# A change to a kernel

A Trainium2 kernel in raw Bass. Each change is traced through the code before it is run; then its result is given, and at the end why.

## The inputs

From the reference program:

~~~python
D_MODEL = 1024
BATCH = 1
SEQ = 512
DEPTH = 1
DEC_BATCH = 8
DEC_SEQ = 8
PAST_LEN = 2048
PAGE_SIZE = 128
HEAD_DIM = 64
SCALE = HEAD_DIM ** -0.5
BLOCK = 128
STEPS = 128
POOL_WINDOWS = (2, 4, 8, 16)
POOL_GROUPS = len(POOL_WINDOWS)
POOL_CH = 128
POOL_WIDTH = POOL_GROUPS * POOL_CH
POOL_OUT = D_MODEL // POOL_GROUPS
POOL_STATE = max(POOL_WINDOWS) - 1
DIL_GROUPS = ((STEPS * 1, 1), (STEPS * 4, 4), (STEPS * 16, 16))
N_DIL = len(DIL_GROUPS)
DIL_HEADS = 4
DIL_WIDTH = N_DIL * DIL_HEADS * HEAD_DIM
DIL_OUT = DIL_HEADS * HEAD_DIM
SWA_WINDOW = STEPS
SWA_HEADS = 8
SWA_KV_HEADS = 2
SWA_GROUP = SWA_HEADS // SWA_KV_HEADS
N_BUCKETS = 32
MAX_DISTANCE = 2048
N_ATTN_HEADS = N_DIL * DIL_HEADS + SWA_HEADS
N_EXPERTS = 64
TOP_K = 8
EXPERT_FF = 256
SHARED_FF = 256
ROUTED_SCALE = 2.5
MOE_BLOCK = 128
EPS = 1e-6
IN_WIDTH = sum(IN_SPLITS)
kernel_name = 'hybrid_pool_dilated_swa_moe_step'
~~~

The reference program's inputs, by name, type and shape:

~~~text
x_prompt: float32 [1, 512, 1024]
x_sample: float32 [8, 8, 1024]
cache_b1: float32 [1, 8, 128, 2, 4, 64]
cache_b2: float32 [1, 8, 512, 2, 4, 64]
cache_b3: float32 [1, 8, 2048, 2, 4, 64]
cache_c: float32 [1, 8, 128, 2, 2, 64]
state_pool: float32 [1, 8, 15, 512]
c_prompt: float32 [1, 1024]
c_sample: float32 [8, 1024]
rel_bias: float32 [32, 20]
w_ada: float32 [1, 1024, 6144]
b_ada: float32 [1, 6144]
g_pre_mix: float32 [1, 1024]
g_post_mix: float32 [1, 1024]
g_pre_ffn: float32 [1, 1024]
g_post_ffn: float32 [1, 1024]
w_in: float32 [1, 1024, 6656]
pool_w: float32 [1, 4, 128, 256]
pool_scale: float32 [1, 1024]
w_b_up: float32 [1, 256, 1024]
w_c_up: float32 [1, 512, 1024]
sinks: float32 [1, 8]
w_out: float32 [1, 1024, 1024]
w_router: float32 [1, 1024, 64]
router_bias: float32 [1, 64]
we_gate: float32 [1, 64, 1024, 256]
we_up: float32 [1, 64, 1024, 256]
we_down: float32 [1, 64, 256, 1024]
ws_gate: float32 [1, 1024, 256]
ws_up: float32 [1, 1024, 256]
ws_down: float32 [1, 256, 1024]
~~~

## The kernel

This version passes the check below. Parts that the changes do not touch are left out, as marked.

~~~python
from contextlib import ExitStack
import numpy as np
import concourse.bass as bass
from concourse import mybir
F32 = mybir.dt.float32
I32 = mybir.dt.int32
U32 = mybir.dt.uint32
ACT = mybir.ActivationFunctionType
ALU = mybir.AluOpType
AX = mybir.AxisListType.X
P = 128
D = 1024
KD = D // P
SEQ = 512
NB, NT = 8, 8
NS = NB * NT
TOK = SEQ + NS
PT_ = SEQ // P
TILES = PT_ + 1
HD = 64
SCALE = HD ** -0.5
POOLW = (2, 4, 8, 16)
PSTATE = 15
GATE0 = 3584
NE, TOPK, FF = 64, 8, 256
RSCALE = 2.5
EPS = 1e-6
MASK = -1e30
NBLK = (TOK * TOPK + NE * (P - 1)) // P // 2 * 2 + 2
CACHE = (128, 512, 2048)
BINS = 33
GW = 384
NK = 136
SK = P + NS
def parts(t):
    return P if t < PT_ else NS
def toks(t):
    return slice(t * P, t * P + parts(t))
def plan():
    fills = []
    ring = {"set": list(range(8)), "n": 0}
    def fill(key, who, bank=None):
        if bank is None:
            bank = ring["set"][ring["n"] % len(ring["set"])]
            ring["n"] += 1
        fills.append((key, who, bank))
# ... lines 47 to 121 left out
    for m in range(KD):
        for h in range(2):
            for what in ("ga", "gb", "gc"):
                fill((what, m, h), "A")
            for what in ("oa", "ob", "oc"):
                fill((what, m, h), "D")
    def routed(t):
        fill(("h2T", t, 0), "A")
        fill(("h2T", t, 1), "D")
        fill(("rt", t), "A")
    def shared_down(t):
        fill(("saT", t), "A")
        fill(("sy", t, 0), "A")
        fill(("sy", t, 1), "A")
# ... lines 136 to 156 left out
UNITS = ([(k, t, p) for k in (1, 2) for t in range(4) for p in range(2)]
         + [(0, t, p) for t in range(4) for p in range(2)]
         + [("C", t, p) for t in range(4) for p in range(4)])
LAGT, LAGO = 2, 3
NKF = 54
COMBINE_AT = 27
def heads(unit):
    kind, _, p = unit
    return [2 * p, 2 * p + 1] if kind == "C" else [p, p + 2]
def key_blocks(unit):
    kind, t, _ = unit
    if kind in (1, 2):
        return [(t, 0)]
    return ([(t - 1, 0)] if t else []) + [(t, P)]
def head_cols(unit):
    return P if unit[0] in (1, 2) else 2 * P
def after_unit(u):
    if u < 0 or u >= len(UNITS):
        return []
    out = []
    kind, t, p = UNITS[u]
    if kind == "C" and p == 3:
        out.append(("ocT", t))
    if u == COMBINE_AT + 3:
        out += [("bT", t) for t in range(PT_)]
    return out
def key_fills():
    blocks = [("C", b, 0, 0) for b in range(NB)]
    blocks += [(0, b, 0, p) for b in range(NB) for p in range(2)]
    blocks += [(1, b, r, p) for b in range(NB) for r in range(4) for p in range(2)]
    blocks += [(2, b, r, p) for b in range(NB) for r in range(8) for p in range(2)]
    return [blocks[4 * n:4 * n + 4] for n in range(NKF)]
def loads():
# ... lines 190 to 192 left out
    for kv in "KV":
        for key in [("c0", 0), ("c1", 0), ("c1", 1)] + [("c2", q) for q in range(4)]:
            out.append(((kv,) + key, n % 4))
            n += 1
    out.append((("wc",), 0))
    for m in range(KD):
        out.append((("gate", m), 1 + m % 3))
    out += [(("wout", 0), 0), (("wout", 1), 1), (("wsgu",), 2), (("wsd",), 3)]
    return out
SLOT = 4096
A_HT = 4 * SLOT
A_QT = A_HT + KD * TOK
A_KT = A_QT + 10 * TOK
A_KTM = A_KT + 7 * TOK
A_VTM = A_KTM + TILES * 896
A_ZT = A_VTM + TILES * 896
A_BT = A_ZT + 4 * TOK
A_OCT = A_BT + 2 * TOK
A_SC = A_OCT + 4 * TOK
ARENA = 52480
UE = 16 + SEQ + NB * (PSTATE + NT)
def consts():
    def bucket(d):
        n = np.asarray(d, np.int64)
        log = np.log(np.maximum(n, 1) / 16) / np.log(2048 / 16)
        return np.where(n < 16, n, np.minimum(16 + (log * 16).astype(np.int64), 31))
# ... lines 219 to 254 left out
def build(nc, x_prompt, x_sample, cache_b1, cache_b2, cache_b3, cache_c, state_pool, c_prompt, c_sample,
# ... lines 256 to 259 left out
    PLAN = plan()
    INDEX = {key: n for n, (key, _, _) in enumerate(PLAN)}
    RANK = {}
    for n, (key, who, _) in enumerate(PLAN):
        RANK[key] = sum(1 for k in PLAN[:n] if k[1] == who)
    LOADS = loads()
    KEYS = key_fills()
    caches = (cache_b1, cache_b2, cache_b3)
    outs_p, outs_s = (b1_p, b2_p, b3_p), (b1_s, b2_s, b3_s)
    with ExitStack() as ctx:
        def sem(name):
            return ctx.enter_context(nc.semaphore(name))
        def sb(name, shape, dt=F32):
            return ctx.enter_context(nc.sbuf_tensor(name, shape, dt))
        arena = sb("arena", [P, ARENA])
        def at(off, *dims):
            n = int(np.prod(dims))
            v = arena[:, off:off + n]
            if len(dims) == 2:
                v = v.rearrange("p (a b) -> p a b", b=dims[1])
            if len(dims) == 3:
                v = v.rearrange("p (a b c) -> p a b c", b=dims[1], c=dims[2])
            return v
# ... lines 283 to 302 left out
        psb = [ctx.enter_context(nc.psum_tensor(f"bank{n}", [P, 512], F32))[:, :] for n in range(8)]
# ... lines 304 to 307 left out
        toep = nc.dram_tensor("toep", [20, P, GW], F32, kind="Internal").ap()
        sbias = nc.dram_tensor("sbias", [20, NT, NK], F32, kind="Internal").ap()
        mods = nc.dram_tensor("mods", [9, 6, D], F32, kind="Internal").ap()
        fold = nc.dram_tensor("fold", [2, SEQ, 264], F32, kind="Internal").ap()
        h2rows = nc.dram_tensor("h2rows", [TOK, D], F32, kind="Internal").ap()
        yacc = nc.dram_tensor("yacc", [TOK + P, D], F32, kind="Internal").ap()
        slot = [at(n * SLOT, SLOT) for n in range(4)]
# ... lines 315 to 363 left out
        gsig = at(A_KTM, 6, 288)
        msum = at(A_KTM + 6 * 288, 4, 288)
        A_H2 = 24576
        A_W1 = A_QT
        h2T = at(A_HT, KD, TOK)
        mixed = at(A_H2 + 4608, TILES, D)
        ysh = mixed
        x1 = at(A_H2 + 9728, TILES, D)
        A_M = A_H2 + 14848
# ... lines 373 to 376 left out
        A_R = A_M + 9 * D
# ... lines 378 to 384 left out
        starts = at(A_R + 1408, 4, NE)
        top8 = at(A_R + 1664, TILES, TOPK)
        idxf = at(A_R + 1704, TILES, TOPK)
        rowk = at(A_R + 1744, TILES, TOPK)
        slotf = at(A_R + 1784, TILES, TOPK)
        blkf = at(A_R + 1824, TILES, TOPK)
        rowi = arena[:, A_R + 1864:A_R + 1904].bitcast(U32)
        sloti = arena[:, A_R + 1904:A_R + 1944].bitcast(I32)
        idxu = arena[:, A_R + 1944:A_R + 1984].bitcast(U32)
        rowtok = arena[:, A_R + 1984:A_R + 1984 + NBLK + 2].bitcast(U32)
        bexpf = at(A_R + 2104, 8)
        topm = [at(A_W1 + 6144 + 512 * t, TOPK, NE) for t in range(PT_)] + [at(7168, TOPK, NE)]
        prod = at(A_M + 2560, TOPK * NE)
        ohslot = at(A_M + 3072, TOPK, P)
        ohblk = at(A_M + 4096, 2, TOPK * NBLK)
        sgat = at(6144, 3, 256)
        saT = at(6912, 2, P)
        wexp = [at(n * A_W1, 6144) for n in range(2)]
        xg = at(A_M, 2, D)
        xT = at(A_M + 2048, 2, D)
        act3 = at(A_M + 4096, 6, FF)
        aT = at(A_M + 5632, 2, FF)
        yb = at(A_M + 6144, 2, D)
        g2mod = at(8 * D, 2, D)
# ... lines 409 to 441 left out
        wgu_in = [sem("wgu_in0"), sem("wgu_in1")]
        wd_in = [sem("wd_in0"), sem("wd_in1")]
# ... lines 444 to 446 left out
        t_done, xt_act, xt_dve, gu_done, e_ready, a_ready, at_done, at_ready, d_done, y_act, y_dve = (
            sem(n) for n in ("t_done", "xt_act", "xt_dve", "gu_done", "e_ready", "a_ready", "at_done",
                             "at_ready", "d_done", "y_act", "y_dve"))
# ... lines 450 to 453 left out
        def wait_fill(eng, key):
            eng.wait_ge(fills_done, INDEX[key] + 1)
            return psb[PLAN[INDEX[key]][2]]
        def wait_emptied(eng, key):
            eng.wait_ge(emptied[PLAN[INDEX[key]][1]], RANK[key] + 1)
        def bank_for(pe, key):
            n = INDEX[key]
            bank = PLAN[n][2]
            for m in range(n - 1, -1, -1):
                if PLAN[m][2] == bank:
                    wait_emptied(pe, PLAN[m][0])
                    break
            return psb[bank]
        def slot_of(key):
            return next(s for k, s in LOADS if k == key)
        def pieces(key):
            n = {"ada": 1, "in": 1, "wc": 1, "gate": 3, "wout": 1, "wsgu": 2, "wsd": 2}.get(key[0])
            if n is None:
                n = {"c0": 2, "c1": 4, "c2": 2}[key[1]]
            return n
        def slot_total(key):
            s = slot_of(key)
            total = 0
            for k, q in LOADS:
                if q == s:
                    total += 16 * pieces(k)
                if k == key:
                    return total
        def wait_load(eng, key):
            eng.wait_ge(slot_in[slot_of(key)], slot_total(key))
            return slot[slot_of(key)]
        LAST = {("ada", g): ("ada", g) for g in range(12)}
# ... lines 486 to 496 left out
        VORD = [("c0", 0), ("c1", 0), ("c1", 1), ("c2", 0), ("c2", 1), ("c2", 2), ("c2", 3)]
        COPY_AT = [("k", 0, 0), ("k", 2, 0), ("v", 0, 0), ("v", 2, 0), ("S", 4), ("S", 16), ("ga", 1, 0), ("ga", 4, 0)]
        U_OUTS = 2
        COPIES = 5 * NB
        KV_OUTS = 2 * (4 * 2 + 2 + 4)
# ... lines 502 to 507 left out
        blocki = at(A_R + 2240, 3, P).bitcast(I32)
# ... lines 509 to 511 left out
        def _(sp):
            def load(key):
                s = slot_of(key)
                before = None
# ... lines 516 to 603 left out
            def sample_rows(q):
                return bass.AP(tensor=mods.tensor, offset=(6 + q) * D, ap=[[6 * D, NB], [0, NT], [1, D]])
            def spread(to, rows, done):
                for n, q in enumerate(rows):
                    sp.dma_start(to[:, 2 * n, :], mods[0:1, q, :].broadcast_to([P, D])).then_inc(done, 16)
                    sp.dma_start(to[0:NS, 2 * n + 1, :], sample_rows(q)).then_inc(done, 16)
# ... lines 610 to 682 left out
            for key in kload[3:]:
                load(key)
            for key, _ in LOADS:
                if key[0] == "V":
                    load(key)
            sp.wait_ge(fills_done, INDEX[("SnC",)] + 1)
            sp.dma_start(wb, w_b_up[0].rearrange("(k p) n -> p k n", p=P)).then_inc(merge_in, 16)
            sp.dma_start(pw, pool_w[0].rearrange("g c o -> c g o")).then_inc(merge_in, 16)
            for m in range(3):
                load(("gate", m))
            load(("wc",))
            sp.dma_start(x1[:, 0:PT_, :], x_prompt[0].rearrange("(t p) d -> p t d", p=P)).then_inc(xres_in, 16)
            sp.dma_start(x1[0:NS, PT_, :], x_sample.rearrange("b t d -> (b t) d")).then_inc(xres_in, 16)
            for m in range(3, KD):
                load(("gate", m))
            load(("wout", 1))
            load(("wsd",))
            load(("wout", 0))
            sp.wait_ge(mix_ready, 2 * KD)
            sp.wait_ge(mods_out, 32)
            spread(gmod, (2,), gmod_in)
            spread(modf, (4, 3), modf_in)
            sp.dma_start(const2, const[:, P:3 * P].rearrange("p (a b) -> p a b", b=P)).then_inc(moe_in, 16)
            sp.dma_start(rbias, router_bias.broadcast_to([P, NE])).then_inc(moe_in, 16)
            load(("wsgu",))
            for t in range(TILES):
                n = parts(t)
# ... lines 710 to 713 left out
            def expert_weights(j, e, done):
                if done is not None:
                    sp.wait_ge(gu_done, done)
                sp.dma_start(wexp[j][:, 0:2048],
                             we_gate[0, e].rearrange("a (p k) n -> p (a k n)", k=KD)).then_inc(wgu_in[j], 16)
                sp.dma_start(wexp[j][:, 2048:4096],
                             we_up[0, e].rearrange("a (p k) n -> p (a k n)", k=KD)).then_inc(wgu_in[j], 16)
                if done is not None:
                    sp.wait_ge(d_done, done)
                sp.dma_start(wexp[j][:, 4096:6144],
                             we_down[0, e].rearrange("a (p k) n -> p (a k n)", k=2)).then_inc(wd_in[j], 16)
            for j in range(2):
                expert_weights(j, slice(j, j + 1), None)
# ... lines 727 to 735 left out
            n_pairs = sp.value_load(pairs[0:1, 0:1], min_val=1, max_val=NBLK // 2)
            sp.wait_ge(d_done, 2 * n_pairs + 2)
            sp.dma_start(g2mod[:, 0, :], mods[0:1, 5, :].broadcast_to([P, D])).then_inc(g2_in, 16)
            sp.dma_start(g2mod[0:NS, 1, :], sample_rows(5)).then_inc(g2_in, 16)
# ... lines 740 to 755 left out
        def _(pool):
            steps = [0]
            def link(ins):
                steps[0] += 1
                ins.then_inc(pool_step, 1)
                pool.wait_ge(pool_step, steps[0])
# ... lines 762 to 829 left out
            with pool.Fori(0, n_pairs) as i:
                for j in range(2):
                    pool.wait_ge(t_done, 2 * i + j + 3)
                    pool.tensor_copy(icol[:, j:j + 1], rowtok[:, bass.ds(2 * i + j + 2, 1)]).then_inc(icol_ready, 1)
                    pool.wait_ge(icol_ready, 2 * i + j + 3)
                    pool.sem_inc(gather_ticks, 1)
# ... lines 836 to 838 left out
                for j in range(2):
                    pool.tensor_copy(scol[:, j:j + 1], addrow[:, bass.ds(2 * i + j, 1)]).then_inc(cols_ready, 1)
                    pool.tensor_copy(wcol[:, j:j + 1], wtab[:, bass.ds(2 * i + j, 1)]).then_inc(cols_ready, 1)
                pool.wait_ge(cols_ready, 4 * i + 4)
                for j in range(2):
# ... lines 844 to 851 left out
        def _(act):
            steps = [0]
            def link(ins):
                steps[0] += 1
                ins.then_inc(act_step, 1)
                act.wait_ge(act_step, steps[0])
            def empty(key, out, pick=lambda b: b):
                bank = wait_fill(act, key)
                act.activation(out, pick(bank), ACT.Copy).then_inc(emptied["A"], 1)
            act.wait_ge(crow_in, 32)
            act.activation(crow[0:9, D:2 * D], crow[0:9, 0:D], ACT.Exp, scale=-1.0).then_inc(c_exp, 1)
            act.wait_ge(x_in, 32)
            act.wait_ge(ubuf_ready, 1)
# ... lines 865 to 876 left out
            for t in range(TILES + 1):
                if t < TILES:
# ... lines 879 to 881 left out
                    act.activation(hbuf[0:r, t % 2, :], xall[0:r, t, :], ACT.Copy,
                                   scale=stat[0:r, 0, t:t + 1]).then_inc(xn_ready, 1)
                if t >= 1:
                    u = t - 1
# ... lines 886 to 921 left out
            for s in range(len(UNITS) + LAGO):
# ... lines 923 to 942 left out
                if s - LAGO == COMBINE_AT:
                    act.wait_ge(cm_ready, 1)
                    act.activation(cmb[:, 1:4, :], cmb[:, 1:4, :], ACT.Exp).then_inc(ce_ready, 1)
                for key in after_unit(s - LAGO):
                    if key[0] == "ocT":
# ... lines 948 to 978 left out
            for m in range(KD):
                for h in range(2):
                    n = 2 * m + h
                    for j, what in enumerate(("ga", "gb", "gc")):
# ... lines 983 to 985 left out
                        act.activation(gsig[:, 3 * h + j, :], bank[:, 0:288], ACT.Exp,
                                       scale=-1.0).then_inc(emptied["A"], 1)
            def norm_tile(n, t, src):
                r = parts(t)
                k = 2 * t + n
                act.wait_ge(ssq_ready, TILES + k - 1)
                act.activation(junk2[0:r, :], src[0:r, t, :], ACT.Square,
                               accum_out=stat[0:r, n, t:t + 1]).then_inc(ssq_ready, 1)
                act.wait_ge(ms_ready, k + 1)
                act.activation(stat[0:r, n, t:t + 1], stat[0:r, n, t:t + 1], ACT.Sqrt).then_inc(root_ready, 1)
            def routed(t):
                r = parts(t)
                empty(("h2T", t, 0), h2T[:, 0:4, toks(t)],
                      lambda b: b[:, 0:4 * r].rearrange("p (k n) -> p k n", k=4))
                bank = wait_fill(act, ("rt", t))
                act.activation(scores[0:r, t, :], bank[0:r, 0:NE], ACT.Exp, scale=-1.0).then_inc(emptied["A"], 1)
            for t in range(TILES):
                r = parts(t)
                empty(("mix", t, 0), mixed[0:r, t, 0:512], lambda b: b[0:r, :])
                wait_emptied(act, ("mix", t, 0))
                wait_emptied(act, ("mix", t, 1))
                norm_tile(1, t, mixed)
                act.wait_ge(x1_ready, t + 1)
                norm_tile(2, t, x1)
                act.wait_ge(rn_ready, 2 * t + 3)
                if t >= 2:
                    wait_fill(act, ("h2T", t - 2, 1))
                    act.wait_ge(h2_out, 16 * (t - 1))
                act.activation(hbuf2[0:r, t % 2, :], x1[0:r, t, :], ACT.Copy,
                               scale=stat[0:r, 2, t:t + 1]).then_inc(xn_ready, 1)
                if t >= 2:
                    routed(t - 2)
            def shared_rest(t):
                r = parts(t)
                empty(("saT", t), saT[:, :, 0:r], lambda b: b[:, 0:2 * r].rearrange("p (k n) -> p k n", k=2))
                for h in range(2):
                    empty(("sy", t, h), ysh[0:r, t, 512 * h:512 * h + 512], lambda b: b[0:r, :])
            def shared_in(t):
                r = parts(t)
                bank = wait_fill(act, ("sgu", t))
                if t >= 1:
                    act.wait_ge(sact_ready, t)
                act.activation(sgat[0:r, 0, :], bank[0:r, 0:FF], ACT.Exp, scale=-1.0)
                act.activation(sgat[0:r, 1, :], bank[0:r, 0:FF], ACT.Copy)
                act.activation(sgat[0:r, 2, :], bank[0:r, FF:2 * FF], ACT.Copy).then_inc(emptied["A"], 1)
            routed(TILES - 2)
            shared_in(0)
            routed(TILES - 1)
            for t in range(1, TILES):
                shared_in(t)
                shared_rest(t - 1)
            shared_rest(TILES - 1)
            act.wait_ge(tables_ready, 1)
            n_pairs = act.value_load(pairs[0:1, 0:1], min_val=1, max_val=NBLK // 2)
            with act.Fori(0, n_pairs) as i:
                for j in range(2):
                    act.wait_ge(t_done, 2 * i + j + 3)
                    act.activation(xT[:, j, 0:512], psb[2 * j][:, :], ACT.Copy).then_inc(xt_act, 1)
                for j in range(2):
                    act.wait_ge(gu_done, 2 * i + j + 3)
                    act.activation(act3[:, 3 * j, :], psb[4 + j][:, 0:FF], ACT.Exp, scale=-1.0).then_inc(e_ready, 1)
                for j in range(2):
                    act.wait_ge(at_done, 2 * i + j + 1)
                    act.activation(aT[:, j, :], psb[j][:, 0:2 * P], ACT.Copy).then_inc(at_ready, 1)
                    act.wait_ge(added, 2 * i + j + 1)
                    act.wait_ge(d_done, 2 * i + j + 3)
                    act.wait_ge(cols_ready, 4 * i + 2 * j + 2)
                    act.activation(yb[:, j, 0:512], psb[6 if j == 0 else 2][:, :], ACT.Copy,
                                   scale=wcol[:, j:j + 1]).then_inc(y_act, 1)
            for t in range(TILES):
                r = parts(t)
                act.wait_ge(f_in[t], 16)
                act.activation(junk2[0:r, :], ysh[0:r, t, :], ACT.Square,
# ... lines 1059 to 1062 left out
        def _(dve):
            steps = [0]
            def link(ins):
                steps[0] += 1
                ins.then_inc(dve_step, 1)
                dve.wait_ge(dve_step, steps[0])
            def empty(key, out, pick=lambda b: b):
                bank = wait_fill(dve, key)
                dve.tensor_copy(out, pick(bank)).then_inc(emptied["D"], 1)
# ... lines 1072 to 1082 left out
            def ada_group(g):
                bank = wait_fill(dve, ("ada", g))
                v = ada[0:9, 512 * g:512 * g + 512]
                dve.tensor_tensor(v, bank[0:9, :], v, ALU.add).then_inc(emptied["D"], 1)
            def ada_row(q, gain, plus, mark):
                v = ada[0:9, q * D:(q + 1) * D]
                wait_emptied(dve, ("ada", 2 * q + 1))
                ins = dve.scalar_tensor_tensor(v, v, plus, gains[0:9, gain * D:(gain + 1) * D], ALU.add, ALU.mult)
                if mark:
                    ins.then_inc(mods_rows, 1)
            def norm_root(st, sums, roots):
                dve.wait_ge(ssq_ready, sums)
                dve.tensor_scalar(st, st, 1.0 / D, EPS, ALU.mult, ALU.add).then_inc(ms_ready, 1)
                dve.wait_ge(root_ready, roots)
                dve.reciprocal(st, st).then_inc(rn_ready, 1)
                dve.wait_ge(rn_ready, roots)
# ... lines 1099 to 1135 left out
                dve.tensor_copy(us[:, c, :, PSTATE:], new.rearrange("p (b t) -> p b t", b=NB)).then_inc(emptied["D"], 1)
# ... lines 1137 to 1155 left out
                dve.tensor_copy(vTM[:, t, 768:896], bank[:, 128:256]).then_inc(emptied["D"], 1)
# ... lines 1157 to 1218 left out
                    def view(x):
                        return x.rearrange("p (h c) -> p h c", h=2)[:, :, lo:]
# ... lines 1221 to 1321 left out
                    dve.tensor_tensor(msum[:, 1, :], bank[:, 0:288], gs[:, 1, :], ALU.mult).then_inc(emptied["D"], 1)
                    bank = wait_fill(dve, ("oc", m, h))
                    dve.tensor_tensor(msum[:, 2, :], bank[:, 0:288], gs[:, 2, :], ALU.mult).then_inc(emptied["D"], 1)
                    wait_emptied(dve, ("oc", m, h))
                    link(dve.tensor_tensor(msum[:, 3, :], msum[:, 0, :], msum[:, 1, :], ALU.add))
                    dve.tensor_tensor(mixT[:, m, 288 * h:288 * h + 288], msum[:, 3, :], msum[:, 2, :],
                                      ALU.add).then_inc(mix_ready, 1)
            iota = const2[:, 1, :]
            def routed(t):
                r = parts(t)
                empty(("h2T", t, 1), h2T[:, 4:8, toks(t)],
                      lambda b: b[:, 0:4 * r].rearrange("p (k n) -> p k n", k=4))
                if t == 0:
                    dve.wait_ge(moe_in, 32)
                    dve.memset(ones, 1.0)
                sc, se = scores[0:r, t, :], sel[0:r, t, :]
                wait_emptied(dve, ("rt", t))
                link(dve.tensor_scalar(sc, sc, 1.0, None, ALU.add))
                link(dve.reciprocal(sc, sc))
                link(dve.tensor_tensor(se, sc, rbias[0:r, :], ALU.add))
                link(dve.max(top8[0:r, t, :], se))
                link(dve.max_index(idxu[0:r, TOPK * t:TOPK * t + TOPK], top8[0:r, t, :], se))
                link(dve.tensor_copy(idxf[0:r, t, :], idxu[0:r, TOPK * t:TOPK * t + TOPK]))
                tm = topm[t][0:r]
                link(dve.tensor_tensor(tm, iota[0:r, 0:NE].unsqueeze(1).broadcast_to([r, TOPK, NE]),
                                       idxf[0:r, t, :].unsqueeze(2).broadcast_to([r, TOPK, NE]), ALU.is_equal))
                dve.tensor_reduce(maskt[0:r, t, :], tm.rearrange("p k e -> p e k"), AX, ALU.add).then_inc(masks_ready, 1)
            for t in range(TILES):
                r, s = parts(t), t // PT_
                empty(("mix", t, 1), mixed[0:r, t, 512:1024], lambda b: b[0:r, :])
                norm_root(stat[0:r, 1, t:t + 1], TILES + 2 * t + 1, 2 * t + 2)
                if t == 0:
                    dve.wait_ge(gmod_in, 16 * 2)
                    dve.wait_ge(xres_in, 32)
# ... lines 1356 to 1366 left out
            def shared_act(t):
                r = parts(t)
                wait_emptied(dve, ("sgu", t))
                e, g, u = (sgat[0:r, n, :] for n in range(3))
                link(dve.tensor_scalar(e, e, 1.0, None, ALU.add))
                link(dve.reciprocal(e, e))
                link(dve.tensor_tensor(g, g, e, ALU.mult))
                if t >= 1:
                    wait_fill(dve, ("saT", t - 1))
                dve.tensor_tensor(sact[0:r, :], g, u, ALU.mult).then_inc(sact_ready, 1)
            routed(TILES - 2)
            shared_act(0)
            routed(TILES - 1)
            shared_act(1)
            total, nblk, ends, r0 = (starts[:, n, :] for n in range(4))
# ... lines 1382 to 1392 left out
                dve.tensor_tensor(sel[0:r, t, :], bank[0:r, 0:NE], r0[0:r, :], ALU.add).then_inc(emptied["D"], 1)
# ... lines 1394 to 1447 left out
            dve.tensor_copy(addrow, addf).then_inc(emptied["D"], 1)
# ... lines 1449 to 1453 left out
            with dve.Fori(0, n_pairs) as i:
                for j in range(2):
                    dve.wait_ge(t_done, 2 * i + j + 3)
                    dve.tensor_copy(xT[:, j, 512:1024], psb[2 * j + 1][:, :]).then_inc(xt_dve, 1)
                for j in range(2):
                    e, g, a = (act3[:, 3 * j + n, :] for n in range(3))
                    dve.wait_ge(e_ready, 2 * i + j + 1)
                    dve.tensor_scalar(e, e, 1.0, None, ALU.add).then_inc(dve_loop, 1)
                    dve.wait_ge(dve_loop, 6 * i + 3 * j + 1)
                    dve.reciprocal(e, e).then_inc(dve_loop, 1)
                    dve.wait_ge(dve_loop, 6 * i + 3 * j + 2)
                    dve.tensor_tensor(g, psb[4 + j][:, 0:FF], e, ALU.mult).then_inc(dve_loop, 1)
                    dve.wait_ge(dve_loop, 6 * i + 3 * j + 3)
                    dve.tensor_tensor(a, psb[4 + j][:, FF:2 * FF], g, ALU.mult).then_inc(a_ready, 1)
                for j in range(2):
                    dve.wait_ge(added, 2 * i + j + 1)
                    dve.wait_ge(d_done, 2 * i + j + 3)
                    dve.wait_ge(cols_ready, 4 * i + 2 * j + 2)
                    dve.tensor_scalar(yb[:, j, 512:1024], psb[7 if j == 0 else 3][:, :], wcol[:, j:j + 1], None,
# ... lines 1473 to 1486 left out
        def _(pe):
            def close(ins):
                ins.then_inc(fills_done, 1)
            def mm(out, lhsT, rhs, first, last):
                return pe.matmul(out, lhsT, rhs, start=first, stop=last)
            pe.wait_ge(consts_in, 48)
# ... lines 1493 to 1497 left out
            def ada_group(g):
                bank = bank_for(pe, ("ada", g))
                w = wait_load(pe, ("ada", g))
                if g == 0:
                    wait_emptied(pe, ("cT",))
                for k in range(KD):
                    ins = mm(bank[0:9, :], cT[:, k, :], w[:, 512 * k:512 * k + 512], k == 0, k == KD - 1)
                close(ins)
            def transposed_rows(key, t, src):
                r = parts(t)
                for h in range(2):
                    bank = bank_for(pe, (key, t, h))
                    for k in range(4):
                        ins = pe.transpose(bank[:, k * r:(k + 1) * r], src[0:r, 4 * h + k:D:KD], ident[0:r, 0:r])
                    close(ins)
# ... lines 1513 to 1536 left out
            def by_channel(key, w, col):
                for h in range(2):
                    bank = bank_for(pe, key + (h,))
                    for k in range(KD):
                        ins = mm(bank[:, 0:288], w[:, 512 * k + col:512 * k + col + P],
                                 hT[:, k, 288 * h:288 * h + 288], k == 0, k == KD - 1)
                    close(ins)
            def by_token(key, w, col, t, folded):
                bank = bank_for(pe, key)
                r = parts(t)
                for k in range(KD):
                    x = hT[:, k, t:SEQ:4] if folded and t < PT_ else hT[:, k, toks(t)]
                    ins = mm(bank[0:r, 0:256], x, w[:, 512 * k + col:512 * k + col + 256], k == 0, k == KD - 1)
                close(ins)
# ... lines 1551 to 1671 left out
            def cached(kv, kind, b, r, p):
                if kind == "C":
                    return slot[slot_of((kv, "c0", 0))][:, 128 * b:128 * b + 128]
                if kind == 0:
                    c = 1024 + 256 * b + 128 * p
                    return slot[slot_of((kv, "c0", 0))][:, c:c + 128]
                if kind == 1:
                    c = 1024 * (b % 4) + 256 * r + 128 * p
                    return slot[slot_of((kv, "c1", b // 4))][:, c:c + 128]
                c = 2048 * (b % 2) + 256 * r + 128 * p
                return slot[slot_of((kv, "c2", b // 2))][:, c:c + 128]
            def load_of(kv, kind, b):
                return (kv, "c0", 0) if kind in ("C", 0) else (kv, "c1", b // 4) if kind == 1 else (kv, "c2", b // 2)
            def row_cols(x, kind, b, r):
                if kind == "C":
                    return x[:, 64 * b:64 * b + 64]
                v = x.rearrange("p (b h t) -> p b h t", b=NB, h=2)[:, b]
                if kind == 0:
                    return x[:, 16 * b:16 * b + 16]
                if kind == 1:
                    return v[:, :, r::4]
                return v[:, :, r]
# ... lines 1694 to 1778 left out
            for m in range(KD):
                wg = wait_load(pe, ("gate", m))
                for h in range(2):
                    cols = slice(288 * h, 288 * h + 288)
# ... lines 1783 to 1796 left out
                    for c in range(2):
                        ins = mm(bank[:, 0:288], wb[:, c, m * P:(m + 1) * P], bT[:, c, cols], c == 0, c == 1)
                    close(ins)
                    wait_load(pe, ("wc",))
                    bank = bank_for(pe, ("oc", m, h))
                    for c in range(4):
                        ins = mm(bank[:, 0:288], wc[:, D * c + m * P:D * c + (m + 1) * P], ocT[:, c, cols], c == 0, c == 3)
                    close(ins)
            w = wait_load(pe, ("wsd",))
            wr = w[:, 2048:2048 + KD * NE]
            def routed(t):
                pe.wait_ge(h_ready, TILES + t + 1)
                transposed_rows("h2T", t, hbuf2[:, t % 2, :])
                r = parts(t)
                bank = bank_for(pe, ("rt", t))
                for h in range(2):
                    wait_emptied(pe, ("h2T", t, h))
                for k in range(KD):
                    ins = mm(bank[0:r, 0:NE], h2T[:, k, toks(t)], wr[:, NE * k:NE * (k + 1)], k == 0, k == KD - 1)
                close(ins)
            for t in range(TILES):
                r = parts(t)
                for h in range(2):
                    wo = wait_load(pe, ("wout", h))
                    bank = bank_for(pe, ("mix", t, h))
                    for m in range(KD):
# ... lines 1823 to 1829 left out
            def shared_down(t):
# ... lines 1831 to 1836 left out
                for h in range(2):
                    bank = bank_for(pe, ("sy", t, h))
                    wait_emptied(pe, ("saT", t))
                    for k in range(2):
                        c = D * k + 512 * h
                        ins = mm(bank[0:r, :], saT[:, k, 0:r], w[:, c:c + 512], k == 0, k == 1)
                    close(ins)
            def shared_in(t):
                r = parts(t)
                wait_load(pe, ("wsgu",))
                bank = bank_for(pe, ("sgu", t))
                for k in range(KD):
                    ins = mm(bank[0:r, :], h2T[:, k, toks(t)], wgu[:, k], k == 0, k == KD - 1)
                close(ins)
# ... lines 1851 to 1893 left out
            for n in range(3):
                ins = mm(bank[0:1, n * P:(n + 1) * P], bexpf[:, 3 + n:4 + n], ident[:, :], True, True)
            close(ins)
            pe.wait_ge(tables_ready, 1)
            wait_emptied(pe, ("sy", TILES - 1, 1))
            n_pairs = pe.value_load(pairs[0:1, 0:1], min_val=1, max_val=NBLK // 2)
            pe.sem_inc(wgu_in[1], 32)
            pe.sem_inc(wd_in[1], 16)
            pe.sem_inc(t_done, 2)
            pe.sem_inc(gu_done, 2)
            pe.sem_inc(d_done, 2)
            pe.sem_inc(y_act, 1)
            pe.sem_inc(y_dve, 1)
            with pe.Fori(0, n_pairs) as i:
                for j in range(2):
                    if j == 1:
                        pe.wait_ge(y_act, 2 * i + 1)
                        pe.wait_ge(y_dve, 2 * i + 1)
                    pe.wait_ge(xg_in[j], 16 * i + 16)
                    for k in range(KD):
                        ins = pe.transpose(psb[2 * j + k // 4][:, P * (k % 4):P * (k % 4 + 1)], xg[:, j, k:D:KD],
                                           ident[:, :])
                    ins.then_inc(t_done, 1)
                due = [[pe.value_load(blocki[0:1, n, bass.ds(2 * i + j, 1)], min_val=1, max_val=NE // 2 + 1)
                        for n in range(2)] for j in range(2)]
                side = [pe.value_load(blocki[0:1, 2, bass.ds(2 * i + j, 1)], min_val=0, max_val=1) for j in range(2)]
                weights = [arena[:, bass.ds(A_W1 * side[j], 6144)] for j in range(2)]
                for j in range(2):
                    pe.wait_ge(xt_act, 2 * i + j + 1)
                    pe.wait_ge(xt_dve, 2 * i + j + 1)
                    for n in range(2):
                        pe.wait_ge(wgu_in[n], 32 * due[j][n])
                    wv = weights[j][:, 0:4096].rearrange("p (j k n) -> p k j n", j=2, k=KD)
                    for k in range(KD):
                        ins = mm(psb[4 + j][:, :], xT[:, j, P * k:P * (k + 1)], wv[:, k], k == 0, k == KD - 1)
                    ins.then_inc(gu_done, 1)
                for j in range(2):
                    pe.wait_ge(a_ready, 2 * i + j + 1)
                    for k in range(2):
                        ins = pe.transpose(psb[j][:, k * P:(k + 1) * P], act3[:, 3 * j + 2, k:FF:2], ident[:, :])
                    ins.then_inc(at_done, 1)
                    pe.wait_ge(at_ready, 2 * i + j + 1)
                    for n in range(2):
                        pe.wait_ge(wd_in[n], 16 * due[j][n])
                    for h in range(2):
                        to = psb[(6 if j == 0 else 2) + h]
                        for k in range(2):
                            c = 4096 + D * k + 512 * h
                            ins = mm(to[:, :], aT[:, j, k * P:(k + 1) * P], weights[j][:, c:c + 512], k == 0, k == 1)
                    ins.then_inc(d_done, 1)
_INS = ['x_prompt', 'x_sample', 'cache_b1', 'cache_b2', 'cache_b3', 'cache_c', 'state_pool', 'c_prompt',
        'c_sample', 'rel_bias', 'w_ada', 'b_ada', 'g_pre_mix', 'g_post_mix', 'g_pre_ffn', 'g_post_ffn',
        'w_in', 'pool_w', 'pool_scale', 'w_b_up', 'w_c_up', 'sinks', 'w_out', 'w_router', 'router_bias',
        'we_gate', 'we_up', 'we_down', 'ws_gate', 'ws_up', 'ws_down']
_OUTS = ([(1, SEQ, D), (NB, NT, D)]
         + [(1, 1, min(n, SEQ), 2, 4, HD) for n in CACHE] + [(1, 1, P, 2, 2, HD), (1, 1, PSTATE, 512)]
         + [(1, NB, n, 2, 4, HD) for n in CACHE] + [(1, NB, P, 2, 2, HD), (1, NB, PSTATE, 512)])
def kernel(**inputs):
# ... lines 1952 to 1957 left out
    for name, a in named:
        arrays["in_" + name] = a
        args.append(nc.dram_tensor("in_" + name, a.shape, mybir.dt.from_np(a.dtype), kind="ExternalInput").ap())
    for i, shape in enumerate(_OUTS):
        args.append(nc.dram_tensor(f"out_{i}", shape, F32, kind="ExternalOutput").ap())
# ... lines 1963 to 1966 left out
~~~

## The check

Each version is built for the chip and then run in the instruction-level simulator with its race detector on. The run must end, and the outputs must be finite and agree with the reference within bounds. A version can fail by a data race, a semaphore race, a deadlock, NaN or inf, wrong values, a read of memory that it has not written, or a refusal by the build. The simulator fills memory that was never written with NaN and refuses most reads of bytes that still belong to an earlier tile.

## Change 1, to the kernel above

~~~diff
--- before.py
+++ after.py
@@ -194,10 +194,9 @@
         for key in [("c0", 0), ("c1", 0), ("c1", 1)] + [("c2", q) for q in range(4)]:
             out.append(((kv,) + key, n % 4))
             n += 1
-    out.append((("wc",), 0))
-    for m in range(KD):
-        out.append((("gate", m), 1 + m % 3))
-    out += [(("wout", 0), 0), (("wout", 1), 1), (("wsgu",), 2), (("wsd",), 3)]
+    out.append((("wc",), 1))
+    out += [(("gate", m), (2, 3, 0, 2, 3, 0, 2, 0)[m]) for m in range(KD)]
+    out += [(("wout", 0), 3), (("wout", 1), 2), (("wsd",), 0), (("wsgu",), 1)]
     return out
 SLOT = 4096
 A_HT = 4 * SLOT
@@ -364,6 +363,7 @@
         gsig = at(A_KTM, 6, 288)
         msum = at(A_KTM + 6 * 288, 4, 288)
         A_H2 = 24576
+        A_W0 = 2 * SLOT
         A_W1 = A_QT
         h2T = at(A_HT, KD, TOK)
         mixed = at(A_H2 + 4608, TILES, D)
@@ -393,13 +393,13 @@
         idxu = arena[:, A_R + 1944:A_R + 1984].bitcast(U32)
         rowtok = arena[:, A_R + 1984:A_R + 1984 + NBLK + 2].bitcast(U32)
         bexpf = at(A_R + 2104, 8)
-        topm = [at(A_W1 + 6144 + 512 * t, TOPK, NE) for t in range(PT_)] + [at(7168, TOPK, NE)]
+        topm = [at(A_W1 + 6144 + 512 * t, TOPK, NE) for t in range(PT_)] + [at(A_W0 + 7168, TOPK, NE)]
         prod = at(A_M + 2560, TOPK * NE)
         ohslot = at(A_M + 3072, TOPK, P)
         ohblk = at(A_M + 4096, 2, TOPK * NBLK)
-        sgat = at(6144, 3, 256)
-        saT = at(6912, 2, P)
-        wexp = [at(n * A_W1, 6144) for n in range(2)]
+        sgat = at(A_W0 + 6144, 3, 256)
+        saT = at(A_W0 + 6912, 2, P)
+        wexp = [at(n, 6144) for n in (A_W0, A_W1)]
         xg = at(A_M, 2, D)
         xT = at(A_M + 2048, 2, D)
         act3 = at(A_M + 4096, 6, FF)
@@ -688,16 +688,17 @@
             sp.wait_ge(fills_done, INDEX[("SnC",)] + 1)
             sp.dma_start(wb, w_b_up[0].rearrange("(k p) n -> p k n", p=P)).then_inc(merge_in, 16)
             sp.dma_start(pw, pool_w[0].rearrange("g c o -> c g o")).then_inc(merge_in, 16)
+            load(("wc",))
             for m in range(3):
                 load(("gate", m))
-            load(("wc",))
             sp.dma_start(x1[:, 0:PT_, :], x_prompt[0].rearrange("(t p) d -> p t d", p=P)).then_inc(xres_in, 16)
             sp.dma_start(x1[0:NS, PT_, :], x_sample.rearrange("b t d -> (b t) d")).then_inc(xres_in, 16)
-            for m in range(3, KD):
+            for m in range(3, KD - 1):
                 load(("gate", m))
+            load(("wout", 0))
+            load(("gate", KD - 1))
             load(("wout", 1))
             load(("wsd",))
-            load(("wout", 0))
             sp.wait_ge(mix_ready, 2 * KD)
             sp.wait_ge(mods_out, 32)
             spread(gmod, (2,), gmod_in)
@@ -993,10 +994,12 @@
                                accum_out=stat[0:r, n, t:t + 1]).then_inc(ssq_ready, 1)
                 act.wait_ge(ms_ready, k + 1)
                 act.activation(stat[0:r, n, t:t + 1], stat[0:r, n, t:t + 1], ACT.Sqrt).then_inc(root_ready, 1)
-            def routed(t):
+            def rows_in(t):
                 r = parts(t)
                 empty(("h2T", t, 0), h2T[:, 0:4, toks(t)],
                       lambda b: b[:, 0:4 * r].rearrange("p (k n) -> p k n", k=4))
+            def routed(t):
+                r = parts(t)
                 bank = wait_fill(act, ("rt", t))
                 act.activation(scores[0:r, t, :], bank[0:r, 0:NE], ACT.Exp, scale=-1.0).then_inc(emptied["A"], 1)
             for t in range(TILES):
@@ -1005,6 +1008,8 @@
                 wait_emptied(act, ("mix", t, 0))
                 wait_emptied(act, ("mix", t, 1))
                 norm_tile(1, t, mixed)
+                if t >= 2:
+                    rows_in(t - 2)
                 act.wait_ge(x1_ready, t + 1)
                 norm_tile(2, t, x1)
                 act.wait_ge(rn_ready, 2 * t + 3)
@@ -1028,8 +1033,10 @@
                 act.activation(sgat[0:r, 0, :], bank[0:r, 0:FF], ACT.Exp, scale=-1.0)
                 act.activation(sgat[0:r, 1, :], bank[0:r, 0:FF], ACT.Copy)
                 act.activation(sgat[0:r, 2, :], bank[0:r, FF:2 * FF], ACT.Copy).then_inc(emptied["A"], 1)
+            rows_in(TILES - 2)
             routed(TILES - 2)
             shared_in(0)
+            rows_in(TILES - 1)
             routed(TILES - 1)
             for t in range(1, TILES):
                 shared_in(t)
@@ -1037,21 +1044,38 @@
             shared_rest(TILES - 1)
             act.wait_ge(tables_ready, 1)
             n_pairs = act.value_load(pairs[0:1, 0:1], min_val=1, max_val=NBLK // 2)
+            act.sem_inc(wgu_in[1], 32)
+            act.sem_inc(wd_in[1], 16)
             with act.Fori(0, n_pairs) as i:
+                dues = []
                 for j in range(2):
+                    due = [act.value_load(blocki[0:1, n, bass.ds(2 * i + j, 1)], min_val=1, max_val=NE // 2 + 1)
+                           for n in range(2)]
+                    for n in range(2):
+                        act.wait_ge(wgu_in[n], 32 * due[n])
+                    dues.append(due)
                     act.wait_ge(t_done, 2 * i + j + 3)
                     act.activation(xT[:, j, 0:512], psb[2 * j][:, :], ACT.Copy).then_inc(xt_act, 1)
-                for j in range(2):
-                    act.wait_ge(gu_done, 2 * i + j + 3)
-                    act.activation(act3[:, 3 * j, :], psb[4 + j][:, 0:FF], ACT.Exp, scale=-1.0).then_inc(e_ready, 1)
-                for j in range(2):
+                def turned(j):
+                    for n in range(2):
+                        act.wait_ge(wd_in[n], 16 * dues[j][n])
                     act.wait_ge(at_done, 2 * i + j + 1)
                     act.activation(aT[:, j, :], psb[j][:, 0:2 * P], ACT.Copy).then_inc(at_ready, 1)
+                def result(j):
                     act.wait_ge(added, 2 * i + j + 1)
                     act.wait_ge(d_done, 2 * i + j + 3)
                     act.wait_ge(cols_ready, 4 * i + 2 * j + 2)
                     act.activation(yb[:, j, 0:512], psb[6 if j == 0 else 2][:, :], ACT.Copy,
                                    scale=wcol[:, j:j + 1]).then_inc(y_act, 1)
+                def exps(j):
+                    act.wait_ge(gu_done, 2 * i + j + 3)
+                    act.activation(act3[:, 3 * j, :], psb[4 + j][:, 0:FF], ACT.Exp, scale=-1.0).then_inc(e_ready, 1)
+                exps(0)
+                turned(0)
+                exps(1)
+                turned(1)
+                result(0)
+                result(1)
             for t in range(TILES):
                 r = parts(t)
                 act.wait_ge(f_in[t], 16)
@@ -1327,10 +1351,12 @@
                     dve.tensor_tensor(mixT[:, m, 288 * h:288 * h + 288], msum[:, 3, :], msum[:, 2, :],
                                       ALU.add).then_inc(mix_ready, 1)
             iota = const2[:, 1, :]
-            def routed(t):
+            def rows_in(t):
                 r = parts(t)
                 empty(("h2T", t, 1), h2T[:, 4:8, toks(t)],
                       lambda b: b[:, 0:4 * r].rearrange("p (k n) -> p k n", k=4))
+            def routed(t):
+                r = parts(t)
                 if t == 0:
                     dve.wait_ge(moe_in, 32)
                     dve.memset(ones, 1.0)
@@ -1349,6 +1375,8 @@
             for t in range(TILES):
                 r, s = parts(t), t // PT_
                 empty(("mix", t, 1), mixed[0:r, t, 512:1024], lambda b: b[0:r, :])
+                if t >= 2:
+                    rows_in(t - 2)
                 norm_root(stat[0:r, 1, t:t + 1], TILES + 2 * t + 1, 2 * t + 2)
                 if t == 0:
                     dve.wait_ge(gmod_in, 16 * 2)
@@ -1374,7 +1402,9 @@
                 if t >= 1:
                     wait_fill(dve, ("saT", t - 1))
                 dve.tensor_tensor(sact[0:r, :], g, u, ALU.mult).then_inc(sact_ready, 1)
+            rows_in(TILES - 2)
             routed(TILES - 2)
+            rows_in(TILES - 1)
             shared_act(0)
             routed(TILES - 1)
             shared_act(1)
@@ -1802,7 +1832,7 @@
                     for c in range(4):
                         ins = mm(bank[:, 0:288], wc[:, D * c + m * P:D * c + (m + 1) * P], ocT[:, c, cols], c == 0, c == 3)
                     close(ins)
-            w = wait_load(pe, ("wsd",))
+            w = slot[slot_of(("wsd",))]
             wr = w[:, 2048:2048 + KD * NE]
             def routed(t):
                 pe.wait_ge(h_ready, TILES + t + 1)
@@ -1811,6 +1841,7 @@
                 bank = bank_for(pe, ("rt", t))
                 for h in range(2):
                     wait_emptied(pe, ("h2T", t, h))
+                wait_load(pe, ("wsd",))
                 for k in range(KD):
                     ins = mm(bank[0:r, 0:NE], h2T[:, k, toks(t)], wr[:, NE * k:NE * (k + 1)], k == 0, k == KD - 1)
                 close(ins)
@@ -1897,14 +1928,14 @@
             pe.wait_ge(tables_ready, 1)
             wait_emptied(pe, ("sy", TILES - 1, 1))
             n_pairs = pe.value_load(pairs[0:1, 0:1], min_val=1, max_val=NBLK // 2)
-            pe.sem_inc(wgu_in[1], 32)
-            pe.sem_inc(wd_in[1], 16)
             pe.sem_inc(t_done, 2)
             pe.sem_inc(gu_done, 2)
             pe.sem_inc(d_done, 2)
             pe.sem_inc(y_act, 1)
             pe.sem_inc(y_dve, 1)
             with pe.Fori(0, n_pairs) as i:
+                side = [pe.value_load(blocki[0:1, 2, bass.ds(2 * i + j, 1)], min_val=0, max_val=1) for j in range(2)]
+                weights = [arena[:, bass.ds((A_W1 - A_W0) * side[j] + A_W0, 6144)] for j in range(2)]
                 for j in range(2):
                     if j == 1:
                         pe.wait_ge(y_act, 2 * i + 1)
@@ -1914,33 +1945,34 @@
                         ins = pe.transpose(psb[2 * j + k // 4][:, P * (k % 4):P * (k % 4 + 1)], xg[:, j, k:D:KD],
                                            ident[:, :])
                     ins.then_inc(t_done, 1)
-                due = [[pe.value_load(blocki[0:1, n, bass.ds(2 * i + j, 1)], min_val=1, max_val=NE // 2 + 1)
-                        for n in range(2)] for j in range(2)]
-                side = [pe.value_load(blocki[0:1, 2, bass.ds(2 * i + j, 1)], min_val=0, max_val=1) for j in range(2)]
-                weights = [arena[:, bass.ds(A_W1 * side[j], 6144)] for j in range(2)]
-                for j in range(2):
+                def gate_up(j, ks):
                     pe.wait_ge(xt_act, 2 * i + j + 1)
                     pe.wait_ge(xt_dve, 2 * i + j + 1)
-                    for n in range(2):
-                        pe.wait_ge(wgu_in[n], 32 * due[j][n])
                     wv = weights[j][:, 0:4096].rearrange("p (j k n) -> p k j n", j=2, k=KD)
-                    for k in range(KD):
+                    for k in ks:
                         ins = mm(psb[4 + j][:, :], xT[:, j, P * k:P * (k + 1)], wv[:, k], k == 0, k == KD - 1)
-                    ins.then_inc(gu_done, 1)
-                for j in range(2):
+                    return ins
+                def turn(j):
                     pe.wait_ge(a_ready, 2 * i + j + 1)
                     for k in range(2):
                         ins = pe.transpose(psb[j][:, k * P:(k + 1) * P], act3[:, 3 * j + 2, k:FF:2], ident[:, :])
                     ins.then_inc(at_done, 1)
+                def down(j, h):
                     pe.wait_ge(at_ready, 2 * i + j + 1)
-                    for n in range(2):
-                        pe.wait_ge(wd_in[n], 16 * due[j][n])
-                    for h in range(2):
-                        to = psb[(6 if j == 0 else 2) + h]
-                        for k in range(2):
-                            c = 4096 + D * k + 512 * h
-                            ins = mm(to[:, :], aT[:, j, k * P:(k + 1) * P], weights[j][:, c:c + 512], k == 0, k == 1)
-                    ins.then_inc(d_done, 1)
+                    to = psb[(6 if j == 0 else 2) + h]
+                    for k in range(2):
+                        c = 4096 + D * k + 512 * h
+                        ins = mm(to[:, :], aT[:, j, k * P:(k + 1) * P], weights[j][:, c:c + 512], k == 0, k == 1)
+                    return ins
+                gate_up(0, range(KD)).then_inc(gu_done, 1)
+                gate_up(1, range(KD // 2))
+                turn(0)
+                gate_up(1, range(KD // 2, KD)).then_inc(gu_done, 1)
+                down(0, 0)
+                turn(1)
+                down(0, 1).then_inc(d_done, 1)
+                down(1, 0)
+                down(1, 1).then_inc(d_done, 1)
 _INS = ['x_prompt', 'x_sample', 'cache_b1', 'cache_b2', 'cache_b3', 'cache_c', 'state_pool', 'c_prompt',
         'c_sample', 'rel_bias', 'w_ada', 'b_ada', 'g_pre_mix', 'g_post_mix', 'g_pre_ffn', 'g_post_ffn',
         'w_in', 'pool_w', 'pool_scale', 'w_b_up', 'w_c_up', 'sinks', 'w_out', 'w_router', 'router_bias',
~~~

### Trace

1. Hunks, in order.
   - `loads`: new slots. wc→1, gates→2,3,0,2,3,0,2,0, wout0→3, wout1→2, wsd→0, wsgu→1.
   - `A_W0 = 2*SLOT` = 8192. `topm[4]`, `sgat`, `saT` and `wexp[0]` are shifted by it.
   - SP: wc is issued before the gates, wout0 before gate 7, and wsd last before the `mix_ready` wait.
   - ACT and DVE: `rows_in` is split from `routed` and called earlier (`emptied`, h2T banks).
   - ACT loop: value loads of `blocki`, waits on `wgu_in`/`wd_in`, the two `sem_inc`, and a new order of exps/turned/result.
   - PE: the wsd wait moves into `routed`. The loop drops its weight waits, takes `side` earlier, and interleaves gate_up/turn/down.

2. Do LOADS order and SP order agree per slot? Slot totals are sums in LOADS order.
   - LOADS gives slot 0: g2,g5,g7,wsd; slot 1: wc,wsgu; slot 2: g0,g3,g6,wout1; slot 3: g1,g4,wout0.
   - SP issues wc,g0,g1,g2,x1,g3,g4,g5,g6,wout0,g7,wout1,wsd,wsgu. Filtered by slot, this is the same four lists, so `slot_total` fits each wait.

3. Can SP block PE? If `load` waits for the slot's earlier key to be used (that body is partly left out), g3 waits for m=0, g4 for m=1, g5 for m=2 and g6 for m=3. wout0 then waits for m=4 and g7 for m=5. When SP stands at wout0, g5 and g6 are already issued, so PE can finish m=4 through m=6. wout1 waits for m=6 and wsd for m=7. wsgu follows `mix_ready` 16, which comes after the last `oc`, so wc in slot 1 is free. No cycle.

4. Arena, in columns.
   - `wexp[0]` is 8192..14336, sgat 14336..15104, saT 15104..15360 and topm[4] 15360..15872. All lie below A_HT = 16384.
   - wsd occupies 0..2560 (`w[:, 2048:2048+512]` is its last part) and wsgu 4096..8192. Neither meets `wexp[0]`, so shared-expert weights survive the early expert load.
   - The region overlays wout1 (slot 2) and wout0 (slot 3). Formerly 0..6144 overlaid wout0 and wout1, so the prior readers are the same ones, the `mix` matmuls.
   - sgat and topm[4] are written by ACT and DVE after the fifth mix tile was emptied, which follows every read of wout0. The SP lines between `load(("wsgu",))` and the expert load are left out.

5. `g2mod` sits at 8192..10240, now inside `wexp[0]`. Could its DMA hit weights still being read or written? SP first has `sp.wait_ge(d_done, 2 * n_pairs + 2)`. The initial 2 plus 2 per pair means all down matmuls have finished. Those followed `at_ready`, which ACT raised after `wd_in[n]` reached the due count on both sides. Closed for every load counted in the last block's due.

6. `wc`, `wgu` and the `load` destinations are defined in left-out lines. `w` and `wout` go through `slot_of`. Nothing printed contradicts the new slots.

7. ACT split: does the order of `emptied["A"]` still equal RANK? Trip t=2: mix(2,0), then h2T(0,0), then rt(0); the same as before, because norm tiles raise other semaphores. The tail is h2T(3,0), rt(3), sgu(0), h2T(4,0), rt(4), unchanged. On DVE, mix(t,1) is followed by h2T(t-2,1). In the tail h2T(4,1) precedes `shared_act(0)`, which increments only `dve_step` and `sact_ready`. Ranks hold.

8. Can the earlier `rows_in` deadlock? At t=2 ACT finishes `norm_tile(1,2)` only after DVE's `ms_ready`. DVE first does rows_in(0), which waits for the fill h2T(0,1). PE needs `h_ready` TILES+1, the result for tile 0, whose ACT input (`xn_ready`) was issued in ACT trip 0. Neither engine is needed in a later state. ACT's old code already waited for fill h2T(t-2,1) before rewriting hbuf2, so that protection stays.

9. PE `routed` uses `wr` after `wait_load(pe, ("wsd",))`, which now precedes the router matmuls. The base address comes from `slot_of`, so removing the early wait loses nothing.

10. Weight waits, gate/up: PE reads weights[j] after `xt_act >= 2i+j+1`. ACT raises that with an activation issued after `wgu_in[n] >= 32*due[n]` for that j. At i=0, j=0 the xt_act value is 1, raised after the due waits of block 0. The down weights go through `at_ready`, raised after the `wd_in` waits. The order is transitive through completion increments.
    - The offset increments 32 and 16 are issued on ACT before its own waits, so their order on one queue is kept. No printed wait elsewhere uses them.
    - `blocki` on ACT is read after `tables_ready`, the same gate PE uses.

11. Deadlock in the loop? ACT waits for block 1's gate/up weights before exps(0).
    - If block 1 follows block 0 on the same side, the load needs gu_done of block 0. That needs xt_act(0), which is already raised, and `xt_dve`.
    - If the load had to stand behind a down load waiting for d_done(0), there would be a cycle. The old PE also held gate_up(1) on that count before down(0), so the dependence is not new.
    - turned(1) may wait for wd needing d_done(0). PE reaches down(0,1) through at_ready(0) and a_ready(1), and exps(1) precedes turned(1). No cycle.

12. Loop walk at i=0: gate_up(0) gives gu_done 3, ACT exps(0), DVE a_ready 1, PE turn(0), at_done 1, aT(0). Meanwhile gate_up(1)'s second half gives gu_done 4, then exps(1), a_ready 2, down(0,0), turn(1), down(0,1) with d_done 3, and down(1) with d_done 4. Each wait has its earlier producer. The last trip has the same form.

13. PSUM banks.
    - turn(0) lands in bank 0 between the halves of the bank 5 accumulation. By the Trainium skill's PSUM page a transpose clears bits only in its own bank, so bank 5 keeps its sum.
    - Bank 1 for turn(1): its xT reader was covered by xt_dve(0).
    - Banks 2 and 3 for down(1): covered by xt_act/xt_dve(1). Banks 6 and 7: the previous results are covered by the `y_act`/`y_dve >= 2i+1` waits.
    - Banks 4 and 5: the next trip's writes follow a_ready.

14. Reuse in SBUF: aT[j] is rewritten next trip after result(1) waited for d_done 2i+4. SP overwrites gate/up after gu_done, which for j=1 is raised only on the second half, and down after d_done. PE matmuls complete in program order by the skill's TensorE page, so d_done on down(j,1) covers down(j,0).

15. Weighing: no fault follows from the printed lines. The riskiest access is PE's read of expert weights without its own DMA wait, closed by ACT's `wgu_in` and `wd_in` waits ahead of `xt_act` and `at_ready`. The remaining doubt is left-out address definitions near the shifted slots. The forecast is a pass.

Verdict before the run: it passes the check (chance of passing: 79 in 100).

### Result

The version passed the check.

## Why change 1 passed

A near version failed with a semaphore race:

~~~text
SemaphoreRace: Activation (I-1598) waits for semaphore $172 wgu_in1 >= 32, which can be met by SP (I-360) (incremented it to 16), SP (I-361) (incremented it to 32) and also by PE (I-6934) (incremented it to 64): on hardware the wait may pass after either.
~~~

From that version to this one:

~~~diff
--- before.py
+++ after.py
@@ -1045,4 +1045,6 @@
             act.wait_ge(tables_ready, 1)
             n_pairs = act.value_load(pairs[0:1, 0:1], min_val=1, max_val=NBLK // 2)
+            act.sem_inc(wgu_in[1], 32)
+            act.sem_inc(wd_in[1], 16)
             with act.Fori(0, n_pairs) as i:
                 dues = []
@@ -1927,6 +1929,4 @@
             wait_emptied(pe, ("sy", TILES - 1, 1))
             n_pairs = pe.value_load(pairs[0:1, 0:1], min_val=1, max_val=NBLK // 2)
-            pe.sem_inc(wgu_in[1], 32)
-            pe.sem_inc(wd_in[1], 16)
             pe.sem_inc(t_done, 2)
             pe.sem_inc(gu_done, 2)
~~~

Expert weights could most easily have broken here. PE reads `weights[j]` with no DMA wait of its own. ACT waits `act.wait_ge(wgu_in[n], 32 * due[n])` before raising `xt_act`, and waits on `wd_in[n]` before raising `at_ready`. PE waits for both.

The offsets belong to the same counting. The near version added them on PE while ACT did the waiting. Its message names ACT's wait `wgu_in1 >= 32`, which SP (I-361) meets by reaching 32, or PE (I-6934) by its increment to 64, with nothing ordering PE's increment before that wait, after it, or after SP's increments. In this version `act.sem_inc(wgu_in[1], 32)` and `act.sem_inc(wd_in[1], 16)` stand before ACT's loop, so the offset precedes every such wait in the waiter's own program. In the kernel before the change both the increments and the waits were on PE.

The rule comes from the message: unless increments already ordered before a wait meet it, an increment that could meet it in place of those it counts must be ordered after the wait or after the increments that it counts. The message names only `wgu_in1`. By the printed order the `wd_in` offset was already ordered in the near version: ACT's first `wd_in` wait, in `turned(0)`, comes after `exps(0)` waited for `gu_done` 3, which PE raises after its own `wd_in` increment. That half was not run alone. By the printed counts the near order looks harmless on a chip, since a late offset only delays larger thresholds, and SP's later gate/up load needs PE's `gu_done`. Not run.

The trace in hindsight. The forecast was right. Step 10 decided it: the weight waits reach PE through `xt_act` and `at_ready`, and the offsets are "issued on ACT before its own waits", which is exactly where the near version differs. Recounted: `gu_done` 3 and 4, `d_done` 3 and 4, slot lists, `wexp[0]` 8192..14336, and `topm[4]` ending at 15872 all hold. Steps 3, 4 and 6 leaned on left-out lines: the body of `load`, the SP lines before the first expert load, and the definitions of `wc` and `wgu`. Step 11 leaned on the unprinted SP expert loop. The pass settles those doubts for the simulator with this input; other routings are not run.

To carry over. When waits on a semaphore move to another engine, check that start offsets added to that semaphore still cannot meet those waits in place of other increments, as when they are ordered before those waits, or else after them or after the increments that they count, and that every reader of the data is reached through the new waiter's completion increments.
